# A change to a kernel

A Trainium2 kernel in Tile. Each change is traced through the code before it is run; then its result is given, and at the end why.

## The inputs

From the reference program:

~~~python
D_MODEL = 1024
BATCH = 1
SEQ = 1024
DEPTH = 1
D_RNN = D_MODEL
RNN_HEADS = 8
RNN_BLOCK = D_RNN // RNN_HEADS
RNN_CONV = 4
RG_C = 8.0
ATT_HEADS = 8
HEAD_DIM = 128
ATT_WIDTH = ATT_HEADS * HEAD_DIM
Q_BLOCK = 128
D_FF = 3 * D_MODEL
FFN_CONV = 3
EPS = 1e-6
IN_SPLITS = (D_RNN, D_RNN, ATT_WIDTH, ATT_WIDTH, ATT_WIDTH, D_MODEL, D_MODEL)
D_IN = sum(IN_SPLITS)
kernel_name = "hybrid_rglru_stickbreak_adaln_convffn"
_drawn_inputs = setup_inputs
def setup_inputs(seed: int = 0) -> dict:
    key = jax.random.key(seed)
    ks = jax.random.split(key, 24)
    n = jax.random.normal
    L, D = DEPTH, D_MODEL
    u = jax.random.uniform(ks[10], (L, D_RNN), minval=0.9, maxval=0.999)
    a0 = u ** (1.0 / RG_C)
    lam = jnp.log(a0) - jnp.log1p(-a0)
    return {
        "x": n(ks[0], (BATCH, SEQ, D), jnp.float32),
        "c": n(ks[1], (BATCH, D), jnp.float32),
        "ada_w": n(ks[2], (L, D, 6 * D), jnp.float32) * (0.5 * D ** -0.5),
        "ada_b": n(ks[3], (L, 6 * D), jnp.float32) * 0.01,
        "norm1_g": 1.0 + 0.05 * n(ks[4], (L, D), jnp.float32),
        "w_in": n(ks[5], (L, D, D_IN), jnp.float32) * D ** -0.5,
        "conv_w": n(ks[6], (L, RNN_CONV, D_RNN), jnp.float32) * RNN_CONV ** -0.5,
        "conv_b": n(ks[7], (L, D_RNN), jnp.float32) * 0.01,
        "rg_wa": n(ks[8], (L, RNN_HEADS, RNN_BLOCK, RNN_BLOCK), jnp.float32) * RNN_BLOCK ** -0.5,
        "rg_ba": n(ks[9], (L, D_RNN), jnp.float32) * 0.01,
        "rg_wx": n(ks[11], (L, RNN_HEADS, RNN_BLOCK, RNN_BLOCK), jnp.float32) * RNN_BLOCK ** -0.5,
        "rg_bx": n(ks[12], (L, D_RNN), jnp.float32) * 0.01,
        "rg_lambda": lam.astype(jnp.float32),
        "q_norm_g": 1.0 + 0.05 * n(ks[13], (L, HEAD_DIM), jnp.float32),
        "k_norm_g": 1.0 + 0.05 * n(ks[14], (L, HEAD_DIM), jnp.float32),
        "w_out": n(ks[15], (L, D, D), jnp.float32) * D ** -0.5,
        "norm2_g": 1.0 + 0.05 * n(ks[16], (L, D), jnp.float32),
        "ffn_up": n(ks[17], (L, D, 2 * D_FF), jnp.float32) * D ** -0.5,
        "ffn_conv_w": n(ks[18], (L, FFN_CONV, 2 * D_FF), jnp.float32) * FFN_CONV ** -0.5,
        "ffn_conv_b": n(ks[19], (L, 2 * D_FF), jnp.float32) * 0.01,
        "ffn_down": n(ks[20], (L, D_FF, D), jnp.float32) * D_FF ** -0.5,
    }
def setup_inputs(seed=0):
    import zlib
    import numpy as np
    out = dict(_drawn_inputs(seed))
    spreads = {}
    factors = {'ada_b': 2.856,
     'conv_b': 5.451,
     'rg_ba': 64.0,
     'rg_bx': 25.317,
     'q_norm_g': 8.0,
     'k_norm_g': 8.0,
     'ffn_conv_b': 8.0}
    for name, (base, spread) in spreads.items():
        noise = np.random.default_rng([zlib.crc32(name.encode()), seed]).standard_normal(out[name].shape)
        drawn = base * np.exp(spread * noise) if base else spread * noise
        out[name] = __import__('jax').numpy.asarray(drawn.astype(out[name].dtype))
    for name, factor in factors.items():
        out[name] = (out[name] * factor).astype(out[name].dtype)
    return out
~~~

## The kernel

This version passes the check below. Parts that the changes do not touch are left out, as marked.

~~~python
import math
from contextlib import ExitStack
import concourse.bass as bass
import concourse.tile as tile
from concourse import mybir
from concourse._compat import with_exitstack
from concourse.masks import make_identity
F32 = mybir.dt.float32
F32R = mybir.dt.float32r
I32 = mybir.dt.int32
BF16 = mybir.dt.bfloat16
AF = mybir.ActivationFunctionType
ALU = mybir.AluOpType
P = 128
S = 1024
D = 1024
NB = D // P
H2 = 512
HEADS = 8
DFF = 3072
NF = DFF // P
# ... lines 22 to 24 left out
COLS = [("g1", 8), ("cb", 8), ("ba", 8), ("bx", 8), ("lam", 8), ("g2", 8), ("gq", 1), ("gk", 1), ("cw", 32),
        ("ab", 48), ("fb", 48), ("fw", 144)]
BUFS = {"raw": 2, "wh": 4, "wl": 4, "pre": 4, "beta": 3, "sg": 4}
# ... lines 28 to 30 left out
def trunk(ctx, tc, x, x_t, c, cols, ada_t, w_in, rg_w, w_out, ffn_up, ffn_down, out):
# ... lines 32 to 35 left out
    tt = nc.vector.tensor_tensor
    stt = nc.vector.scalar_tensor_tensor
# ... lines 38 to 40 left out
    B = ctx.enter_context(tc.tile_pool(name="B", bufs=8))
    W = ctx.enter_context(tc.tile_pool(name="W", bufs=2))
    def atile(name):
        return A.tile([P, H2], F32R, tag="a", name=name)
    def btile(name):
        return B.tile([P, S], F32, tag="b", name=name)
    def lo_of(out_, full, hi_):
        return tt(out=out_, in0=full, in1=hi_.bitcast(F32), op=ALU.subtract)
    ident = cst.tile([P, P], F32, name="ident")
    make_identity(nc, ident)
    sel = W.tile([P, 4, P], F32, tag="raw", name="sel").rearrange("p k m -> p (k m)")[:, :256].rearrange("p (a b) -> p a b", a=16)
# ... lines 52 to 67 left out
    cb = one.enter_context(tc.tile_pool(name="cb", bufs=1)).tile([P, D], F32, name="cb")
    gqs = cst.tile([P, 1], F32, name="gqs")
    def rsqrt(pool, src, p, n, scale, name):
# ... lines 71 to 74 left out
        tsc(out=m, in0=src, scalar1=scale, scalar2=EPS, op0=ALU.mult, op1=ALU.add)
        tsc(out=y, in0=m.bitcast(I32), scalar1=1, scalar2=None, op0=ALU.logical_shift_right)
        tsc(out=y, in0=y, scalar1=-1.0, scalar2=float(0x5F3759DF), op0=ALU.mult, op1=ALU.add)
        cur = y.bitcast(F32)
        for _ in range(3):
            stt(out=t, in0=cur, scalar=-0.5, in1=cur, op0=ALU.mult, op1=ALU.mult)
            tt(out=t, in0=t, in1=m, op=ALU.mult)
            stt(out=r, in0=t, scalar=1.5, in1=cur, op0=ALU.add, op1=ALU.mult)
# ... lines 83 to 90 left out
    m1 = one.enter_context(tc.tile_pool(name="m1", bufs=1))
    def wsplit(w, j, n, name, ahead=AHEAD, lo_eng=None):
        kk = 4 // n
        parts = []
        with tc.high_priority(offset=ahead):
            for i in range(NB // kk):
                raw = W.tile([P, kk, n * P], F32, tag="raw", name=f"{name}r{i}", bufs=2)
                for b in range(n):
                    nc.sync.dma_start(raw[:, :, b * P:(b + 1) * P], w[j + b, :, kk * i:kk * i + kk, :])
                wh = W.tile([P, kk, n * P], F32R, tag="wh", name=f"{name}h{i}", bufs=4)
                wl = W.tile([P, kk, n * P], F32R, tag="wl", name=f"{name}l{i}", bufs=4)
                nc.scalar.copy(wh, raw)
                (lo_eng or nc.vector).tensor_tensor(out=wl, in0=raw, in1=wh.bitcast(F32), op=ALU.subtract)
                parts.append((wh, wl))
        return parts
    def dot(t, n):
        stt(out=t, in0=t, scalar=1.0, in1=cb, op0=ALU.mult, op1=ALU.mult, accum_out=mod[:, n:n + 1])
    def modulate(t, n):
        dot(t, n)
        tt(out=mod[:, n:n + 1], in0=mod[:, n:n + 1], in1=col("ab", n), op=ALU.add)
    def halves(t, hf):
        return t[:, hf * H2:(hf + 1) * H2]
    def gemm(acc, parts, hi, lo, hfs, ks=range(NB)):
        for k in ks:
            wh, wl = parts[k // 4]
            for i, (w, r) in enumerate(((wh, hi), (wh, lo), (wl, hi))):
# ... lines 117 to 121 left out
    def load_modulation(j):
        if j == 0:
            both = m1.tile([P, 2, D], F32, tag="vh", name="ada0")
# ... lines 125 to 127 left out
        elif j % 3 < 2:
            both = m1.tile([P, 2, D], F32, tag=("vh", "vl")[j % 3], name=f"ada{j}")
            nc.sync.dma_start(both, ada_t.rearrange("(n p) k -> p n k", p=P)[:, j:j + 9:8, :])
            sh, sc = both[:, 0], both[:, 1]
        else:
            sh = m1.tile([P, D], F32, tag="ah", name=f"ada{j}", bufs=2)
            sc = m1.tile([P, D], F32, tag="al", name=f"ada{8 + j}", bufs=2)
# ... lines 135 to 137 left out
    def scale_shift(j, sc, sh):
# ... lines 139 to 141 left out
        stt(out=s1[:, j:j + 1], in0=mod[:, 8 + j:9 + j], scalar=ab1[:, j:j + 1], in1=col("g1", j),
            op0=ALU.add, op1=ALU.mult)
        return tt(out=mod[:, j:j + 1], in0=mod[:, j:j + 1], in1=col("ab", j), op=ALU.add)
    def first_split(comp, rtag, htag, ltag, eng):
        parts = []
        for i in range(2):
            raw = (W if rtag == "raw" else m1).tile([P, 4, P], F32, tag=rtag, name=f"w{comp}_0r{i}", bufs=BUFS[rtag])
            nc.sync.dma_start(raw, w_in[comp * NB, :, 4 * i:4 * i + 4, :])
            wh = (W if htag == "wh" else m1).tile([P, 4, P], F32R, tag=htag, name=f"w{comp}_0h{i}", bufs=BUFS[htag])
            wl = (W if ltag == "wl" else m1).tile([P, 4, P], F32R, tag=ltag, name=f"w{comp}_0l{i}", bufs=BUFS[ltag])
            nc.scalar.copy(wh, raw)
            eng.tensor_tensor(out=wl, in0=raw, in1=wh.bitcast(F32), op=ALU.subtract)
# ... lines 154 to 169 left out
    xnT = [btile(f"xnT{j}") for j in range(NB)]
    for j in range(NB):
        nc.sync.dma_start(xnT[j], x_t[j * P:(j + 1) * P, :])
    nc.sync.dma_start(cb, c.broadcast_to((P, D)))
    ada0 = load_modulation(0)
    first_w = {3: first_split(3, "raw", "wh", "wl", nc.gpsimd)}
# ... lines 176 to 179 left out
    with tc.high_priority(offset=AHEAD):
        for j in range(NB):
            sq = m1.tile([P, S], F32, tag="y", name=f"sq{j}", bufs=2)
            if j in WHOLE:
                last = act(halves(sq, 0), halves(xnT[j], 0), AF.Square)
                tt(out=halves(sq, 1), in0=halves(xnT[j], 1), in1=halves(xnT[j], 1), op=ALU.mult)
                terms = [(tmp, sq)]
            else:
                sh = m1.tile([P, S], F32R, tag="ah", name=f"sh{j}", bufs=2)
                sl_ = m1.tile([P, S], F32R, tag="al", name=f"sl{j}", bufs=2)
# ... lines 190 to 192 left out
                else:
                    eng = nc.gpsimd if j % 2 == 0 else nc.vector
                    eng.tensor_tensor(out=sq, in0=xnT[j], in1=xnT[j], op=ALU.mult)
                lo_of(sl_, sq, sh)
                terms = [(sel2, sh), (sel2, sl_)]
            for n, (sel_, s_) in enumerate(terms):
                for t in range(NB):
                    mm(st, sel_[:, t], s_[:, t * P:(t + 1) * P], start=(j + t + n == 0),
# ... lines 201 to 207 left out
        act(t_, st, AF.Sqrt, scale=1.0 / D, bias=eps[:R2])
        tsc(out=m, in0=st, scalar1=1.0 / D, scalar2=EPS, op0=ALU.mult, op1=ALU.add)
        nc.vector.reciprocal(r, t_)
        stt(out=t_, in0=r, scalar=-0.5, in1=r, op0=ALU.mult, op1=ALU.mult)
        tt(out=t_, in0=t_, in1=m, op=ALU.mult)
        stt(out=r, in0=t_, scalar=1.5, in1=r, op0=ALU.add, op1=ALU.mult)
        nc.vector.tensor_copy(rr, r)
        split_done = lo_of(rr[32:R2], r[32:R2], rr[32:R2])
        rbs = m1.tile([P, S], F32, tag="y", name="rbs", bufs=2)
# ... lines 217 to 219 left out
        for hf in range(2):
            after = tt(out=halves(xnT[0], hf), in0=halves(xnT[0], hf), in1=rb[hf], op=ALU.mult)
            nc.scalar.copy(halves(rbs, hf), rb[hf])
# ... lines 223 to 225 left out
    for j in range(NB):
# ... lines 227 to 231 left out
        with tc.high_priority(offset=AHEAD):
            if j > 0:
                nc.gpsimd.tensor_tensor(out=xnT[j], in0=xnT[j], in1=rbs, op=ALU.mult)
            for hf in range(2):
                sl = halves(xnT[j], hf)
                hi[j][hf] = atile(f"hh{j}_{hf}")
                lo[j][hf] = atile(f"hl{j}_{hf}")
                for dst in (hi[j][hf], sl):
                    act(dst, sl, AF.Identity, bias=mod[:, j:j + 1], scale=s1[:, j:j + 1])
                last = lo_of(lo[j][hf], sl, hi[j][hf])
# ... lines 242 to 253 left out
    tt(out=ts_, in0=ts_, in1=tu, op=ALU.mult)
    tt(out=tz, in0=ts_, in1=ts_, op=ALU.mult)
    nc.vector.memset(tu, 1.0 / 17)
    for m in (15, 13, 11, 9, 7, 5, 3, 1):
        tt(out=tu, in0=tu, in1=tz, op=ALU.mult)
        nc.vector.tensor_scalar_add(tu, tu, 1.0 / m)
    tt(out=tu, in0=tu, in1=ts_, op=ALU.mult)
    tsc(out=tz, in0=lam, scalar1=-1.0, scalar2=0.0, op0=ALU.mult, op1=ALU.max)
    stt(out=sp8, in0=tu, scalar=2.0, in1=tz, op0=ALU.mult, op1=ALU.add)
# ... lines 263 to 266 left out
    dram = ctx.enter_context(tc.tile_pool(name="dr", bufs=1, space=bass.MemoryType.DRAM))
    ybd = dram.tile([HEADS, P, S], F32, name="ybd")
    gts = dram.tile([2, D], F32, name="gts")
    rkd = dram.tile([HEADS, S], F32, name="rkd")
    x2d = dram.tile([NB, P, D], F32, name="x2d")
    h2d = dram.tile([NB, P, H2], F32, name="h2d")
    yed = dram.tile([NF, P, S], F32, name="yed")
    td = dram.tile([NF, P, S], F32, name="td")
    def proj(comp, h, evac):
        parts = wsplit(w_in, comp * NB + h, 1, f"w{comp}_{h}") if h or comp not in first_acc else None
        for hf in range(2):
# ... lines 278 to 288 left out
    def squares(st, base, hf, acc, nm):
# ... lines 290 to 292 left out
        lo_of(sl_, sq, sh)
        for s_ in (sh, sl_):
            for t in range(4):
                row = base + 4 * hf + t
                mm(st, selr[:, row], s_[:, t * P:(t + 1) * P], start=(row == 0 and s_ is sh),
                   stop=(row == 15 and s_ is sl_))
    def qk(h):
# ... lines 300 to 305 left out
        qh = B.tile([P, S], F32R, tag="b", name=f"qh{h}")
        ql = B.tile([P, S], F32R, tag="b", name=f"ql{h}")
        def evac_q(hf, acc):
            act(halves(qh, hf), acc, AF.Identity, scale=gqs)
            stt(out=halves(ql, hf), in0=acc, scalar=gqs, in1=halves(qh, hf).bitcast(F32),
                op0=ALU.mult, op1=ALU.subtract)
# ... lines 312 to 314 left out
        with tc.high_priority(offset=AHEAD):
# ... lines 316 to 322 left out
            kh = B.tile([P, S], F32R, tag="b", name=f"kh{h}")
            kl = B.tile([P, S], F32R, tag="b", name=f"kl{h}")
            for hf in range(2):
                rb = m1.tile([P, H2], F32, tag="prr", name=f"rb{h}_{hf}", bufs=4)
                nc.sync.dma_start(rb, halves(rkd[h:h + 1], hf).broadcast_to((P, H2)))
                tt(out=kg[hf], in0=rb, in1=kg[hf], op=ALU.mult)
                nc.scalar.copy(halves(kh, hf), kg[hf])
                lo_of(halves(kl, hf), kg[hf], halves(kh, hf))
        return qh, ql, kh, kl, rkq
    def values(h):
        parts = wsplit(w_in, 4 * NB + h, 2, f"wv{h}")
        vh = m1.tile([P, NB, 2 * P], F32R, tag="vh", name=f"vh{h}")
        vl = m1.tile([P, NB, 2 * P], F32R, tag="vl", name=f"vl{h}")
        for tq in range(4):
            hf = tq // 2
            acc = pp.tile([P, H2], F32, tag="acc", name=f"accv{h}_{tq}", bufs=2)
            for k in range(NB):
                wh, wl = parts[k // 2]
                for t in range(2):
                    ts_ = slice((tq % 2 * 2 + t) * P, (tq % 2 * 2 + t + 1) * P)
                    for i, (r, w) in enumerate(((hi, wh), (hi, wl), (lo, wh))):
                        mm(acc[:, t * 2 * P:(t + 1) * 2 * P], r[k][hf][:, ts_], w[:, k % 2],
                           start=(k == 0 and i == 0 and t == 0),
                           stop=(k == NB - 1 and i == 2 and t == 1), skip_group_check=True)
            with tc.high_priority(offset=AHEAD):
                sl = slice(2 * tq, 2 * tq + 2)
                src = acc.rearrange("p (t d) -> p t d", t=2)
                nc.scalar.copy(vh[:, sl], src)
                lo_of(vl[:, sl], src, vh[:, sl])
        return vh, vl
    def attention(h, y, qh, ql, kh, kl, rkq, vt):
        vh, vl = vt
        d0 = (h % 2) * P
        for g in range(NB // 2):
# ... lines 357 to 359 left out
            for e in range(2):
# ... lines 361 to 364 left out
                for i in range((qb + 4) // 4 - 1, -1, -1):
                    k0 = i * H2
                    n = min(H2, wd - k0)
                    last = right is None
# ... lines 369 to 385 left out
                    nc.vector.tensor_tensor_scan(out=rev, data0=rev, data1=rev,
                                                 initial=1.0 if last else right,
                                                 op0=ALU.mult, op1=ALU.bypass)
                    right = st[:, 0:1]
                    last_tt = tt(out=beta[:, :n], in0=beta[:, :n], in1=st[:, 1:n + 1], op=ALU.mult)
# ... lines 391 to 395 left out
                    nc.scalar.copy(ah[i][:, :nk, e], src)
                    lo_of(al[i][:, :nk, e], src, ah[i][:, :nk, e])
            ada = m1.tile([P, D], F32, tag="ada", name=f"ada{h}_{g}")
# ... lines 399 to 401 left out
            py = pp.tile([P, H2], F32, tag="py", name=f"py{h}_{g}", bufs=1)
            nkb = 2 * g + 2
            for kb in range(nkb):
                e0 = 1 if kb == 2 * g + 1 else 0
                for i, (vv, aa) in enumerate(((vh, ah), (vh, al), (vl, ah))):
                    mm(py[:, e0 * P:2 * P], vv[:, kb, d0:d0 + P], aa[kb // 4][:, kb % 4, e0:2],
                       start=(kb == 0 and i == 0), stop=(kb == nkb - 1 and i == 2))
            nc.scalar.copy(y[:, 2 * g * P:(2 * g + 2) * P], py[:, :2 * P])
# ... lines 410 to 417 left out
    def gate_row(i):
# ... lines 419 to 421 left out
        row = m1.tile([P, P], F32, tag="rs_m", name=f"gt{i}r")[:NB]
        nc.vector.tensor_copy(row, ptr)
        nc.sync.dma_start(gts[i].rearrange("(t p) -> t p", p=P), row)
    for h in range(HEADS):
        y = m1.tile([P, S], F32, tag="y", name=f"yb{h}", bufs=2)
        qkh = qk(h)
        if h % 2 == 0:
            sg = gate_b(h)
            vt = values(h)
# ... lines 431 to 436 left out
        for hf in range(2):
            tt(out=halves(y, hf), in0=halves(y, hf), in1=sg[hf], op=ALU.mult)
        nc.sync.dma_start(ybd[h], y)
    early_ga = []
    for h in range(4):
        early_ga.append(btile(f"ga{h}"))
        proj(5, h, lambda hf, acc: act(halves(early_ga[-1], hf), acc, AF.Sigmoid))
    stt(out=s2, in0=mod[:, 32:40], scalar=1.0, in1=col("g2", 0, 8), op0=ALU.add, op1=ALU.mult)
# ... lines 445 to 447 left out
    def acc_tile(name):
        return fps.tile([P, S], F32, tag="acc", name=name, bufs=3)
    m3 = ctx.enter_context(tc.tile_pool(name="m3", bufs=2, side="right"))
    wo = [[None, None] for _ in range(NB)]
    with ExitStack() as both:
        wo1 = both.enter_context(tc.tile_pool(name="wo1", bufs=1))
        def wo_rows(k, tags=None):
            h_, l_ = [], []
            for hf in range(2):
                raw = W.tile([P, H2], F32, tag="raw", name=f"wor{k}_{hf}", bufs=2)
                nc.sync.dma_start(raw, w_out[k * P:(k + 1) * P, hf * H2:(hf + 1) * H2])
                for lst, nm in ((h_, "h"), (l_, "l")):
                    if tags:
                        tag, n = tags[len(h_) + len(l_)]
# ... lines 462 to 464 left out
                nc.scalar.copy(h_[hf], raw)
                lo_of(l_[hf], raw, h_[hf])
            wo[k] = (h_, l_)
        m2 = both.enter_context(tc.tile_pool(name="m2", bufs=2))
        def proj2(comp, h):
            parts = wsplit(w_in, comp * NB + h, 1, f"w{comp}_{h}")
            acc = acc_tile(f"acc{comp}_{h}")
            gemm([halves(acc, 0), halves(acc, 1)], parts, hi, lo, (0, 1))
            return acc
        def t2(tag, h, hf, dt=F32, bufs=2):
            return m2.tile([P, H2], dt, tag=tag, name=f"{tag}{h}_{hf}", bufs=bufs)
        order = [None]
        def act_next(*args, **kw):
            with tc.issue_after(order[0]) if order[0] is not None else ExitStack():
                order[0] = act(*args, **kw).ins
        def lru_head(h):
            acc = proj2(0, h)
            raw = m2.tile([P, 2, P], F32, tag="rg", name=f"rg{h}")
            nc.sync.dma_start(raw, rg_w[h])
            gh = m2.tile([P, 2, P], F32R, tag="rgh", name=f"rgh{h}")
            gl = m2.tile([P, 2, P], F32R, tag="rgl", name=f"rgl{h}")
            nc.scalar.copy(gh, raw)
            lo_of(gl, raw, gh)
            xcs = []
            with tc.high_priority(offset=AHEAD):
                for hf in range(2):
# ... lines 491 to 493 left out
                    for d in (1, 2, 3):
                        i0 = max(0, d - o)
                        stt(out=xc[:, i0:], in0=acc[:, o + i0 - d:o + H2 - d], scalar=col("cw", (3 - d) * NB + h),
                            in1=xc[:, i0:], op0=ALU.mult, op1=ALU.add)
                    xcs.append(xc)
            rs, is_ = [], []
            for hf in range(2):
                xh, xl = t2("xh", h, hf, F32R, 1), t2("xl", h, hf, F32R, 1)
                nc.gpsimd.tensor_scalar(out=xh, in0=xcs[hf], scalar1=1.0, scalar2=None, op0=ALU.mult)
                lo_of(xl, xcs[hf], xh)
                for i, (b, nm, lst) in enumerate((("ba", "r", rs), ("bx", "i", is_))):
# ... lines 505 to 508 left out
                    dst = t2(nm, h, hf)
                    act_next(dst, pg, AF.Sigmoid, bias=col(b, h))
                    lst.append(dst)
            ths = []
            for hf in range(2):
                th = t2("th", h, hf)
                act_next(th, rs[hf], AF.Tanh, scale=sp8[:, h:h + 1])
                tt(out=is_[hf], in0=is_[hf], in1=xcs[hf], op=ALU.mult)
                ths.append(th)
            return rs, is_, ths
        def lru_tail(h, rs, is_, ths):
            as_, hs = [], []
            for hf in range(2):
# ... lines 522 to 524 left out
                stt(out=th, in0=rs[hf], scalar=1.0, in1=th, op0=ALU.add, op1=ALU.mult)
                as_.append(a)
            for hf in range(2):
                act_next(ths[hf], ths[hf], AF.Sqrt)
                tt(out=is_[hf], in0=is_[hf], in1=ths[hf], op=ALU.mult)
                y = t2("hs", h, hf)
                nc.vector.tensor_tensor_scan(out=y, data0=as_[hf], data1=is_[hf],
                                             initial=0.0 if hf == 0 else hs[0][:, H2 - 1:H2],
                                             op0=ALU.mult, op1=ALU.add)
                hs.append(y)
            return hs
        def gate(comp, h, func):
            acc = proj2(comp, h)
            gs = []
            for hf in range(2):
                gs.append(t2(f"gate{comp}", h, hf))
                with tc.high_priority(offset=AHEAD):
                    act_next(gs[hf], halves(acc, hf), func)
            return gs
        gt1 = wo1.tile([P, D], F32, name="gt1", bufs=1)
        nc.sync.dma_start(gt1, gts[0:1].broadcast_to((P, D)))
        for h in range(HEADS):
            mix.append(btile(f"mix{h}"))
            nc.sync.dma_start(mix[h], ybd[h])
            head = lru_head(h)
            gelu = gate(1, h, AF.Gelu_apprx_tanh)
            hs = lru_tail(h, *head)
            ga = gate(5, h, AF.Sigmoid) if h >= len(early_ga) else [halves(early_ga[h], hf) for hf in range(2)]
            for g in (gelu, ga):
                for hf in range(2):
                    tt(out=hs[hf], in0=hs[hf], in1=g[hf], op=ALU.mult)
            for hf in range(2):
                tt(out=halves(mix[h], hf), in0=halves(mix[h], hf), in1=hs[hf], op=ALU.add)
# ... lines 558 to 561 left out
        for hf in range(2):
            for k in range(NB):
                mh[k][hf] = atile(f"mh{k}_{hf}")
                ml[k][hf] = atile(f"ml{k}_{hf}")
                nc.scalar.copy(mh[k][hf], halves(mix[k], hf))
                lo_of(ml[k][hf], halves(mix[k], hf), mh[k][hf])
                if hf == 0 and k < 4:
                    wo_rows(4 + k, [(("xh", 1), ("xl", 1), ("xc", 2), ("xc", 2)), (("r", 2), ("r", 2), ("th", 2), ("th", 2)),
                                    (("i", 2), ("i", 2), ("aa", 2), ("aa", 2)),
                                    (("gate1", 2), ("gate1", 2), ("gate5", 2), ("gate5", 2))][k])
        x2 = []
        def out_block(t):
            hf, ts_ = t // 4, slice((t % 4) * P, (t % 4 + 1) * P)
            xt = btile(f"x2_{t}")
            nc.sync.dma_start(xt, x[t * P:(t + 1) * P, :])
            acc = acc_tile(f"ao{t}")
            for k in range(NB):
                wh, wl = wo[k]
                for i, (m, w) in enumerate(((mh, wh), (mh, wl), (ml, wh))):
                    for nf in range(2):
                        mm(halves(acc, nf), m[k][hf][:, ts_], w[nf],
                           start=(k == 0 and i == 0), stop=(k == NB - 1 and i == 2))
            for nf in range(2):
                og = m2.tile([P, H2], F32, tag="hs", name=f"og{t}_{nf}")
                tt(out=og, in0=halves(acc, nf), in1=halves(gt1, nf), op=ALU.mult)
                tt(out=halves(xt, nf), in0=og, in1=halves(xt, nf), op=ALU.add)
            x2.append(xt)
            nc.sync.dma_start(x2d[t], xt)
            junk = m2.tile([P, D], BF16, tag="hs", name=f"junk2_{t}")
            ss = m3.tile([P, 1], F32, tag="ss", name=f"ss2_{t}")
            act(junk, xt, AF.Square, accum_out=ss)
            r2 = rsqrt(m3, ss, P, 1, 1.0 / D, f"r2_{t}")
            act(xt, xt, AF.Identity, scale=r2)
        def normed(hf, j, dsts):
            px = fps.tile([P, H2], F32, tag="px", name=f"px2{hf}_{j}", bufs=2)
            for u in range(4):
                nc.tensor.transpose(px[:, u * P:(u + 1) * P], x2[4 * hf + u][:, j * P:(j + 1) * P], ident)
            for dst in dsts:
                act(dst, px, AF.Identity, bias=mod[:, 24 + j:25 + j], scale=s2[:, j:j + 1])
        Bm = {n: ([None] * 4, [None] * 4) for n in range(1, 8)}
        for t in range(4):
            out_block(t)
# ... lines 604 to 614 stand in the diff
    H = ctx.enter_context(tc.tile_pool(name="H", bufs=24, reuse_waits="tile"))
    F = ctx.enter_context(tc.tile_pool(name="F", bufs=1, reuse_waits="tile"))
    fps = banks.enter_context(tc.tile_pool(name="ups", bufs=2, space=bass.MemoryType.PSUM, reuse_waits="tile"))
    def bank_tile(name):
# ... lines 619 to 653 stand in the diff
            ks = slice(k * P, (k + 1) * P)
# ... lines 655 to 664 stand in the diff
            product(banks_of[f][0], f, 1, True, True)
            nc.scalar.copy(halves(banks_of[f][1], 1), banks_of[f][0])
        else:
            es, bank = banks_of.pop(f)[1], bank_tile(f"e2_{f}")
            product(bank, f, 2, True, True)
            tt(out=halves(es, 0), in0=bank, in1=halves(es, 1), op=ALU.add)
# ... lines 671 to 677 stand in the diff
                cs[f, i] = btile(f"c{j}")
                act(cs[f, i], y, AF.Identity, bias=col("fb", j), scale=col("fw", 2 * 48 + j))
            else:
                stt(out=cs[f, i][:, d:], in0=y[:, :S - d], scalar=col("fw", (2 - d) * 48 + j), in1=cs[f, i][:, d:],
                    op0=ALU.mult, op1=ALU.add)
        def gate():
            act(cs[f, 0], cs[f, 0], AF.Gelu_apprx_tanh)
# ... lines 685 to 847 stand in the diff
        gt2 = F.tile([P, D], F32, tag="es", name="gt2", bufs=2)
        nc.sync.dma_start(gt2, gts[1:2].broadcast_to((P, D)))
        def down_load(f, part):
            t = in_turn("raw", f"dn{f}_{part}", F32, 2, 4)
            hf = part % 2
            if part < 2:
                nc.sync.dma_start(t, td[f][:, hf * H2:(hf + 1) * H2])
            else:
                nc.sync.dma_start(t, ffn_down[f * P:(f + 1) * P, hf * H2:(hf + 1) * H2])
                nc.gpsimd.tensor_tensor(out=t, in0=t, in1=halves(gt2, hf), op=ALU.mult)
            draws[f, part] = t
        def down_part(f, part):
            place = f % 7
            tile_ = htile if place in (1, 5, 6) else atile
            dparts[f, part] = tile_(f"d{part}h{f}"), tile_(f"d{part}l{f}")
            split(draws.pop((f, part)), *dparts[f, part])
        todo = [(f, part) for f in range(NF) for part in (0, 2, 3, 1)]
        at = [0, 0]
        def prepare(n, upto):
            for _ in range(n):
                if at[1] == len(todo) or todo[at[1]][0] >= upto:
                    return
                while at[0] < min(at[1] + 6, len(todo)):
                    down_load(*todo[at[0]])
                    at[0] += 1
                down_part(*todo[at[1]])
                at[1] += 1
        up(NF - 1, {1: [lambda: prepare(2, 1)], 2: [lambda: prepare(2, 1)], 3: [lambda: prepare(1, 2)],
                    4: [lambda: prepare(1, 2)], 5: [lambda: prepare(2, 2)], 6: [lambda: prepare(4, 3)],
# ... lines 877 to 884 stand in the diff
        def block_of(acc, t, f, nfs, first, last):
            hf, ts_ = t // 4, slice((t % 4) * P, (t % 4 + 1) * P)
            for i, (a, w) in enumerate(((0, 0), (0, 1), (1, 0))):
                for nf in nfs:
                    mm(halves(acc, nf), dparts[f, hf][a][:, ts_], dparts[f, 2 + nf][w], start=(first and i == 0),
                       stop=(last and i == 2))
        for g0 in range(0, NF, GRP):
            final = g0 + GRP == NF
            for hf in range(2):
                ts_of = range(4 * hf, 4 * hf + 4)
                accs = {t: fps.tile([P, S], F32, tag="d", name=f"ad{t}_{g0}", bufs=4) for t in ts_of}
                def close(t, cs_, acc):
                    tt(out=x2[t][:, cs_], in0=acc[:, cs_], in1=x2[t][:, cs_], op=ALU.add)
                    if final:
                        nc.sync.dma_start(out[t * P:(t + 1) * P, cs_], x2[t][:, cs_])
                if final and hf:
                    for t in ts_of:
                        for nfs in ((0, 1),) if t < NB - 2 else ((0,), (1,)):
                            for i in range(GRP):
                                block_of(accs[t], t, g0 + i, nfs, i == 0, i == GRP - 1)
                            close(t, slice(nfs[0] * H2, (nfs[-1] + 1) * H2), accs[t])
                else:
                    for i in range(GRP):
                        for t in ts_of:
                            block_of(accs[t], t, g0 + i, (0, 1), i == 0, i == GRP - 1)
                            if i == GRP - 1:
# ... lines 911 to 916 stand in the diff
                            prepare(4, g0 + GRP + 1)
def lay_out(inputs):
    import numpy as np
    def blocks(w):
        return w.reshape(NB, P, -1, P).transpose(2, 1, 0, 3)
    i = {name: np.asarray(a) for name, a in inputs.items()}
    names = {"g1": "norm1_g", "cb": "conv_b", "ba": "rg_ba", "bx": "rg_bx", "lam": "rg_lambda", "g2": "norm2_g",
             "gq": "q_norm_g", "gk": "k_norm_g", "cw": "conv_w", "ab": "ada_b", "fb": "ffn_conv_b", "fw": "ffn_conv_w"}
    x = i["x"][0]
    laid = {
        "x": x,
        "x_t": x.T,
        "c": i["c"],
        "cols": np.concatenate([i[names[n]].reshape(k, P) for n, k in COLS]).T,
        "ada_t": i["ada_w"][0].T,
        "w_in": blocks(i["w_in"][0]),
        "rg_w": np.stack([i["rg_wa"][0], i["rg_wx"][0]], axis=2),
        "w_out": i["w_out"][0],
        "ffn_up": blocks(i["ffn_up"][0]),
        "ffn_down": i["ffn_down"][0],
    }
    return {name: np.ascontiguousarray(a) for name, a in laid.items()}
def kernel(**inputs):
    import concourse.bacc as bacc
    from concourse.bass_utils import run_bass_kernel_spmd
    nc = bacc.Bacc("TRN2", target_bir_lowering=False, num_devices=1, dynamic_dma_scratch_size=2048)
    arrays, args = {}, []
    for name, a in lay_out(inputs).items():
        arrays[f"in_{name}_dram"] = a
        args.append(nc.dram_tensor(f"in_{name}_dram", a.shape, mybir.dt.from_np(a.dtype), kind="ExternalInput").ap())
    args.append(nc.dram_tensor("out_0_dram", (1, S, D), F32, kind="ExternalOutput").ap())
    with tile.TileContext(nc, schedule_with_timeline_sim=True) as tc:
        trunk(tc, *args)
    r = run_bass_kernel_spmd(nc, [arrays], core_ids=[0])
    return r.results[0]["out_0_dram"]
~~~

## The check

Each version is built for the chip and then run in the instruction-level simulator with its race detector on. The run must end, and the outputs must be finite and agree with the reference within bounds. A version can fail by a data race, a semaphore race, a deadlock, NaN or inf, wrong values, a read of memory that it has not written, or a refusal by the build. The simulator fills memory that was never written with NaN and refuses most reads of bytes that still belong to an earlier tile. Tile gives a tile its slot at its first write; tiles of one tag take their slots in the order in which the code first writes them, while other ready work may be reordered; a deadlock over slots is found when the kernel is built.

## Change 1, to the kernel above

~~~diff
--- before.py
+++ after.py
@@ -604,11 +604,40 @@
         for n, j0 in ((1, 0), (2, 4)):
             for i in range(4):
                 h_, l_ = atile(f"b{n}h{i}"), atile(f"b{n}l{i}")
-                hn = m3.tile([P, H2], F32, tag="hn", name=f"hn0_{j0 + i}")
+                hn = m3.tile([P, H2], F32, tag="hn", name=f"hn0_{j0 + i}", bufs=3)
                 normed(0, j0 + i, (hn, h_))
                 lo_of(l_, hn, h_)
                 nc.sync.dma_start(h2d[j0 + i], hn)
                 Bm[n][0][i], Bm[n][1][i] = h_, l_
+        def in_turn(tag, name, dt, n_w, n_f, count={}):
+            n = count[tag] = count.get(tag, -1) + 1
+            if n % (n_w + n_f) < n_w:
+                return W.tile([P, H2], dt, tag=tag, name=name, bufs=n_w)
+            return F.tile([P, H2], dt, tag=tag, name=name, bufs=n_f)
+        def part_tiles(f, n):
+            if n == 5:
+                return [F.tile([P, H2], F32R, tag=f"x1{a}", name=f"u{a}{f}_5", bufs=2) for a in "hl"]
+            return [in_turn(f"w{a}", f"u{a}{f}_{n}", F32R, 4, 1) for a in "hl"]
+        def split(full, h_, l_):
+            nc.scalar.copy(h_, full)
+            lo_of(l_, full, h_)
+        EARLY = 6
+        ups, ys, cs, raw, banks_of = {}, {}, {}, {}, {}
+        def piece(f, row, half):
+            return ffn_up[f + NF * row, :, 4 * half:4 * half + 4, :]
+        def blk(t):
+            return t.rearrange("p (k m) -> p k m", k=4)
+        def parts_of(f, n, key):
+            h_, l_ = part_tiles(f, n)
+            split(raw[f, key], h_, l_)
+            ups[f, n] = h_, l_
+        def early_weights(f, n):
+            t = raw[f, n] = W.tile([P, H2], F32, tag="raw", name=f"e{n}_{f}", bufs=2)
+            nc.sync.dma_start(blk(t), piece(f, 0, n - 1))
+            parts_of(f, n, n)
+        for f in range(2):
+            for n in (1, 2):
+                early_weights(f, n)
         for t in range(4, NB):
             out_block(t)
     banks.close()
@@ -619,35 +648,41 @@
         return fps.tile([P, H2], F32, tag="q", name=name, bufs=6)
     def htile(name, dt=F32R):
         return H.tile([P, H2], dt, tag="h", name=name)
-    def in_turn(tag, name, dt, n_w, n_f, count={}):
-        n = count[tag] = count.get(tag, -1) + 1
-        if n % (n_w + n_f) < n_w:
-            return W.tile([P, H2], dt, tag=tag, name=name, bufs=n_w)
-        return F.tile([P, H2], dt, tag=tag, name=name, bufs=n_f)
-    def part_tiles(f, n):
-        if n == 5:
-            return [F.tile([P, H2], F32R, tag=f"x1{a}", name=f"u{a}{f}_5", bufs=2) for a in "hl"]
-        return [in_turn(f"w{a}", f"u{a}{f}_{n}", F32R, 4, 1) for a in "hl"]
-    def split(full, h_, l_):
-        nc.scalar.copy(h_, full)
-        lo_of(l_, full, h_)
-    EARLY = 6
-    ORDER = (7, 6, 2, 5, 1, 3, 4)
-    ups, ys, cs, raw, banks_of = {}, {}, {}, {}, {}
-    def piece(f, row, half):
-        return ffn_up[f + NF * row, :, 4 * half:4 * half + 4, :]
-    def blk(t):
-        return t.rearrange("p (k m) -> p k m", k=4)
+    RAWS = {"R": 3, "Q": 2, "a": 2, "d": 2}
     def load(f, key, row, half):
-        t = F.tile([P, H2], F32, tag=f"raw{key}", name=f"{key}{f}", bufs=2)
-        nc.sync.dma_start(blk(t), piece(f, row, half))
-        raw[f, key] = t
+        raw[f, key] = F.tile([P, H2], F32, tag=f"raw{key}", name=f"{key}{f}", bufs=RAWS[key])
+        nc.sync.dma_start(blk(raw[f, key]), piece(f, row, half))
     def add(f, key, row, half):
         nc.gpsimd.dma_start(blk(raw[f, key]), piece(f, row, half), accum_op=ALU.add)
-    def parts_of(f, n, key):
-        h_, l_ = part_tiles(f, n)
-        split(raw[f, key], h_, l_)
-        ups[f, n] = h_, l_
+    def x1(f):
+        parts_of(f, 5, "R")
+        add(f, "R", 0, 0)
+    def x2_(f):
+        parts_of(f, 6, "R")
+        add(f, "R", 0, 1)
+    def x3(f):
+        parts_of(f, 7, "Q")
+    def x4(f):
+        parts_of(f, 3, "R")
+    def a11(f):
+        parts_of(f, 1, "Q")
+        add(f, "Q", 1, 0)
+    def a12(f):
+        parts_of(f, 2, "a")
+    def a22(f):
+        parts_of(f, 4, "d")
+    def load_r(f):
+        load(f, "R", 1, 0)
+        add(f, "R", 1, 1)
+    def load_q(f):
+        load(f, "Q", 0, 0)
+        if f < EARLY:
+            add(f, "Q", 1, 0)
+    def load_a(f):
+        if f >= EARLY:
+            load(f, "a", 0, 1)
+    def load_d(f):
+        load(f, "d", 1, 1)
     def product(bank, f, n, first, last):
         w = ups.pop((f, n))
         for k in range(4):
@@ -655,10 +690,6 @@
             for i, (a, b) in enumerate(((0, 0), (0, 1), (1, 0))):
                 mm(bank, w[a][:, ks], Bm[n][b][k], start=(first and k == 0 and i == 0),
                    stop=(last and k == 3 and i == 2), skip_group_check=True)
-    def early_weights(f):
-        for n, key in ((1, "Q"), (2, "a")):
-            load(f, key, 0, n - 1)
-            parts_of(f, n, key)
     def early(f, n):
         if n == 1:
             banks_of[f] = bank_tile(f"e1_{f}"), F.tile([P, S], F32, tag="es", name=f"es{f}", bufs=2)
@@ -671,7 +702,7 @@
             nc.sync.dma_start(yed[f], es)
     def conv_steps(f):
         if f < 0:
-            return {}
+            return [[]] * 5
         def taps(i, d):
             j, y = ((f, ys[f][0]), (NF + f, ys[f][1]))[i]
             if d == 0:
@@ -685,163 +716,131 @@
         def finish():
             tt(out=cs[f, 0], in0=cs[f, 0], in1=cs[f, 1], op=ALU.mult)
             nc.sync.dma_start(td[f], cs[f, 0])
-        return {1: [lambda: taps(0, 0), lambda: taps(0, 1)], 2: [lambda: taps(0, 2), lambda: taps(1, 0), lambda: taps(1, 1)],
-                3: [lambda: taps(1, 2)], 4: [gate], 5: [finish]}
+        return [[lambda: taps(0, 0), lambda: taps(0, 1)], [lambda: taps(0, 2), lambda: taps(1, 0)],
+                [lambda: taps(1, 1)], [gate, lambda: taps(1, 2)], [finish]]
+    def begin(f):
+        if f >= NF:
+            return
+        bx = bank_tile(f"bx{f}")
+        if f < EARLY:
+            yg = btile(f"yg{f}")
+            nc.sync.dma_start(yg, yed[f])
+            product(bx, f, 6, True, False)
+            yv = btile(f"yv{f}")
+            tt(out=halves(yv, 0), in0=bx, in1=halves(yg, 1), op=ALU.add)
+        else:
+            yg, yv = btile(f"yg{f}"), None
+            product(bx, f, 1, True, False)
+            nc.scalar.copy(halves(yg, 1), bx)
+        begun[f] = bx, yg, yv
     def up(f, extra={}):
-        was_early = f < EARLY
-        if was_early:
-            yg = ys_early.pop(f)
-        else:
-            yg = first_bank[1]
-        yv = btile(f"yv{f}")
+        is_early = f < EARLY
+        bx, yg, yv = begun.pop(f)
+        if yv is None:
+            yv = btile(f"yv{f}")
         ys[f] = yg, yv
         p1, u, v = halves(yg, 1), halves(yv, 0), halves(yv, 1)
+        by = bank_tile(f"by{f}")
         conv_ = conv_steps(f - 1)
-        bank = {}
-        if not was_early:
-            bank["x"] = first_bank[0]
-        nxt = f + 1 < NF
-        for slot, n in enumerate(ORDER, 1):
+        if not is_early:
+            order = (7, 6, 2, 5, 0, 3, 4)
+            todo = {1: [(a12, f)], 2: [(load_q, f + 2)], 3: [(a11, f + 1)], 4: [(x4, f), (x1, f + 1)],
+                    5: [(a22, f), (load_r, f + 3), (load_a, f + 1)], 6: [(x3, f + 1), (load_d, f + 1)], 7: [(x2_, f + 1)]}
+            conv_ = dict(enumerate(conv_, 1))
+        else:
+            order = (7, 5, 0, 3, 4)
+            if f + 1 < EARLY:
+                todo = {1: [(x2_, f + 1)], 2: [(x4, f)], 3: [(a22, f)] + [(x1, f + 2)] * (f + 2 < EARLY), 4: [], 5: [(x3, f + 1)]}
+            else:
+                todo = {1: [(a11, f + 1)], 2: [(x4, f), (x1, f + 1)], 3: [(a22, f)], 4: [(x3, f + 1)], 5: [(x2_, f + 1)]}
+            todo[2] = todo[2] + [(load_q, f + 2)]
+            todo[3] = todo[3] + [(load_r, f + 3), (load_a, f + 1)]
+            todo[4] = todo[4] + [(load_d, f + 1)]
+            conv_ = dict(enumerate(conv_, 1))
+        def total(dst, bank):
+            if is_early:
+                tt(out=dst, in0=bank, in1=p1, op=ALU.add)
+            else:
+                nc.scalar.copy(dst, bank)
+        for slot, n in enumerate(order, 1):
             if n == 7:
-                bank["y"] = bank_tile(f"by{f}")
-                product(bank["y"], f, 7, True, False)
+                product(by, f, 7, True, False)
             elif n == 6:
-                if was_early:
-                    bank["x"] = bank_tile(f"bx{f}")
-                product(bank["x"], f, 6, was_early, False)
-            elif n == 2 and not was_early:
-                bank["z"] = bank_tile(f"bz{f}")
-                product(bank["z"], f, 2, True, True)
+                product(bx, f, 6, False, False)
+            elif n == 2:
+                bz = bank_tile(f"bz{f}")
+                product(bz, f, 2, True, True)
             elif n == 5:
-                product(bank["x"], f, 5, False, False)
-            elif n == 1 and nxt and f + 1 >= EARLY:
-                first_bank[:] = bank_tile(f"bx{f + 1}"), btile(f"yg{f + 1}")
-                product(first_bank[0], f + 1, 1, True, False)
+                product(bx, f, 5, False, False)
+            elif n == 0:
+                begin(f + 1)
             elif n == 3:
-                product(bank["x"], f, 3, False, True)
+                product(bx, f, 3, False, True)
             elif n == 4:
-                product(bank["y"], f, 4, False, True)
-            if slot == 1 and not was_early:
-                parts_of(f, 2, "a")
-            elif slot == 2 and f + 2 < NF:
-                load(f + 2, "Q", 0, 0)
-                if f + 2 < EARLY:
-                    add(f + 2, "Q", 1, 0)
-            elif slot == 3 and nxt and f + 1 >= EARLY:
-                parts_of(f + 1, 1, "Q")
-                add(f + 1, "Q", 1, 0)
-            elif slot == 4:
-                parts_of(f, 3, "R")
-                if nxt:
-                    parts_of(f + 1, 5, "R")
-                    add(f + 1, "R", 0, 0)
-                if f + 2 < NF:
-                    load(f + 2, "R", 1, 0)
-                    add(f + 2, "R", 1, 1)
-            elif slot == 5:
-                parts_of(f, 4, "d")
-                if nxt and f + 1 >= EARLY:
-                    load(f + 1, "a", 0, 1)
-                if f + 2 < NF:
-                    load(f + 2, "d", 1, 1)
-            elif slot == 6 and nxt:
-                parts_of(f + 1, 7, "Q")
-            elif slot == 7 and nxt:
-                parts_of(f + 1, 6, "R")
-                add(f + 1, "R", 0, 1)
+                product(by, f, 4, False, True)
+            for do, g in todo.get(slot, ()):
+                if g < NF:
+                    do(g)
             if n == 6:
-                if was_early:
-                    tt(out=u, in0=bank["x"], in1=p1, op=ALU.add)
-                else:
-                    nc.scalar.copy(u, bank["x"])
-            elif n == 2 and not was_early:
-                tt(out=halves(yg, 0), in0=bank["z"], in1=p1, op=ALU.add)
+                total(u, bx)
+            elif n == 2:
+                tt(out=halves(yg, 0), in0=bz, in1=p1, op=ALU.add)
             elif n == 5:
-                if was_early:
-                    tt(out=v, in0=bank["x"], in1=p1, op=ALU.add)
-                else:
-                    nc.scalar.copy(v, bank["x"])
-                tt(out=v, in0=bank["y"], in1=v, op=ALU.subtract)
-            elif n == 1 and nxt and f + 1 >= EARLY:
-                nc.scalar.copy(halves(first_bank[1], 1), first_bank[0])
+                total(v, bx)
+                tt(out=v, in0=by, in1=v, op=ALU.subtract)
             elif n == 3:
-                if was_early:
-                    tt(out=p1, in0=bank["x"], in1=p1, op=ALU.add)
-                else:
-                    nc.scalar.copy(p1, bank["x"])
+                total(p1, bx)
             elif n == 4:
-                tt(out=u, in0=bank["y"], in1=u, op=ALU.subtract)
+                tt(out=u, in0=by, in1=u, op=ALU.subtract)
             for do in conv_.get(slot, ()):
                 do()
             for do in extra.get(slot, ()):
                 do()
-            if slot == 4 and f + 1 < EARLY:
-                ys_early[f + 1] = btile(f"yg{f + 1}")
-                nc.sync.dma_start(ys_early[f + 1], yed[f + 1])
-    first_bank, ys_early = [None, None], {}
+    begun = {}
     b11, b12, b22 = ([htile(f"n{n}_{i}", F32) for i in range(4)] for n in (11, 12, 22))
     b21 = [F.tile([P, H2], F32, tag="raw", name=f"n21_{i}", bufs=4) for i in range(4)]
     def keep(n, i, full, tile_):
         Bm[n][0][i], Bm[n][1][i] = tile_(f"b{n}h{i}"), tile_(f"b{n}l{i}")
         split(full, Bm[n][0][i], Bm[n][1][i])
     with tc.high_priority(offset=AHEAD):
-        for f in range(2):
-            early_weights(f)
         for i in range(4):
             nc.sync.dma_start(b11[i], h2d[i])
             nc.sync.dma_start(b21[i], h2d[4 + i])
+        for f in range(3):
+            load_r(f)
+    t3 = [None] * 4
     def second_half(i):
         normed(1, i, (b12[i],))
         normed(1, 4 + i, (b22[i],))
-        tt(out=b11[i], in0=b11[i], in1=b12[i], op=ALU.subtract)
-        tt(out=b12[i], in0=b12[i], in1=b22[i], op=ALU.subtract)
-        keep(7, i, b12[i], htile)
-        t2_ = m3.tile([P, H2], F32, tag="hn", name=f"t2_{i}")
-        stt(out=t2_, in0=b22[i], scalar=-1.0, in1=b11[i], op0=ALU.mult, op1=ALU.subtract)
-        keep(6, i, t2_, atile)
-        tt(out=b21[i], in0=b21[i], in1=t2_, op=ALU.add)
+        t3[i] = m3.tile([P, H2], F32, tag="hn", name=f"t3_{i}", bufs=3)
+        tt(out=t3[i], in0=b12[i], in1=b22[i], op=ALU.subtract)
+        tt(out=b12[i], in0=b11[i], in1=b12[i], op=ALU.subtract)
+        tt(out=b11[i], in0=t3[i], in1=b11[i], op=ALU.subtract)
+        nc.gpsimd.dma_start(b21[i], b11[i], accum_op=ALU.add)
+    def early_part(q):
+        if q < 2 * EARLY:
+            early_weights(q // 2, q % 2 + 1)
+    plan = {3: [lambda: keep(7, 0, t3[0], htile)], 4: [lambda: keep(7, 1, t3[1], htile)],
+            5: [lambda: keep(7, 2, t3[2], htile), lambda: x1(0)],
+            6: [lambda: keep(7, 3, t3[3], htile), lambda: keep(6, 0, b11[0], atile), lambda: keep(6, 1, b11[1], atile)],
+            7: [lambda: keep(6, 2, b11[2], atile), lambda: keep(6, 3, b11[3], atile), lambda: keep(5, 0, b12[0], atile)],
+            8: [lambda: keep(5, 1, b12[1], atile), lambda: x2_(0), lambda: load_q(0)],
+            9: [lambda: keep(5, 2, b12[2], atile), lambda: keep(5, 3, b12[3], atile), lambda: load_d(0), lambda: x1(1)],
+            10: [lambda: keep(3, 0, b22[0], htile), lambda: keep(3, 1, b22[1], htile), lambda: x3(0), lambda: load_q(1)],
+            11: [lambda: keep(3, 2, b22[2], htile), lambda: keep(3, 3, b22[3], htile), lambda: keep(4, 0, b21[0], htile),
+                 lambda: keep(4, 1, b21[1], htile)],
+            12: [lambda: keep(4, 2, b21[2], htile), lambda: keep(4, 3, b21[3], htile)]}
     with tc.manual_schedule():
-        steps = [lambda f=f, n=n: early(f, n) for f in range(EARLY) for n in (1, 2)]
-        for s_, do in enumerate(steps):
-            do()
-            if s_ % 2 == 0 and s_ // 2 + 2 < EARLY:
-                early_weights(s_ // 2 + 2)
+        for s_ in range(2 * EARLY + 1):
+            if s_ < 2 * EARLY:
+                early(s_ // 2, s_ % 2 + 1)
+                early_part(s_ + 4)
+            else:
+                begin(0)
             if 2 <= s_ < 6:
                 second_half(s_ - 2)
-            if s_ == 5:
-                load(0, "R", 1, 0)
-                add(0, "R", 1, 1)
-            if s_ == 6:
-                for i in range(4):
-                    keep(5, i, b11[i], atile)
-            elif s_ == 7:
-                parts_of(0, 5, "R")
-                add(0, "R", 0, 0)
-                load(1, "R", 1, 0)
-                add(1, "R", 1, 1)
-                for i in range(2):
-                    keep(3, i, b22[i], htile)
-            elif s_ == 8:
-                load(0, "Q", 0, 0)
-                add(0, "Q", 1, 0)
-                for i in range(2, 4):
-                    keep(3, i, b22[i], htile)
-            elif s_ == 9:
-                for i in range(2):
-                    keep(4, i, b21[i], htile)
-                load(0, "d", 1, 1)
-                load(1, "d", 1, 1)
-            elif s_ == 10:
-                parts_of(0, 7, "Q")
-                load(1, "Q", 0, 0)
-                add(1, "Q", 1, 0)
-                for i in range(2, 4):
-                    keep(4, i, b21[i], htile)
-            elif s_ == 11:
-                parts_of(0, 6, "R")
-                add(0, "R", 0, 1)
-                ys_early[0] = btile("yg0")
-                nc.sync.dma_start(ys_early[0], yed[0])
+            for do in plan.get(s_, ()):
+                do()
         for f in range(NF - 1):
             up(f)
         dparts, draws = {}, {}
@@ -877,8 +876,7 @@
                     7: [lambda: prepare(4, 4)]})
         banks.close()
         fps = ctx.enter_context(tc.tile_pool(name="dps", bufs=4, space=bass.MemoryType.PSUM, reuse_waits="tile"))
-        for do in [d for s_ in conv_steps(NF - 1).values() for d in s_]:
-            do()
+        last_conv = conv_steps(NF - 1)
         for t in range(NB):
             x2[t] = btile(f"x3_{t}")
             nc.sync.dma_start(x2[t], x2d[t])
@@ -911,6 +909,8 @@
                                 close(t, slice(0, S), accs[t])
                         if g0 + hf == 0:
                             prepare(4, GRP + 1)
+                            for do in last_conv[i - 1] if i else ():
+                                do()
                         elif hf == 1:
                             prepare(4, g0 + GRP + 2 + i)
                         elif i == 0:
~~~

### Trace

1. The hunks, in order.
- Hunk 1 (604): `hn` goes from 2 to 3 bufs. `in_turn`, `part_tiles`, `split`, `piece`, `blk`, `parts_of` and `early_weights` move inside the `both` block. Four early weight tiles are split before `out_block(4..7)`, with raws in `W` tag `raw`.
- Hunk 2 (619): `RAWS` gives `rawR` 3 bufs. New helpers are `x1`, `x2_`, `x3`, `x4`, `a11`, `a12`, `a22`, `load_r/q/a/d`.
- Hunk 3 (655): the old `early_weights` is removed.
- Hunk 4 (671): `conv_steps` returns a list of five lists.
- Hunk 5 (685): new `begin(f)`, rewritten `up`, reordered `second_half`, and a `plan` for s_ = 3..12. Tags touched include `q`, `b`, `h`, `a`, `wh`, `wl`, `x1h/l`, `hn` and the raw tags.
- Hunk 6 (877): the final convolution is no longer run before the `x3_{t}` loads; it is only built as `last_conv`.
- Hunk 7 (911): `last_conv[i - 1]` runs inside the down loop at g0 = 0, hf = 0.

2. Hunk 1: is `F` used before it exists? `in_turn` reaches `F` only when `n % 5 == 4`. The four calls (f = 0, 1; n = 1, 2) give counts 0..3 for each of `wh` and `wl`, so all go to `W`. This closes on `if n % (n_w + n_f) < n_w`.

3. Space: `hn` adds 2 KiB and `rawR` 2 KiB. In the up phase the visible tags come to A 64 (32 tiles, inferred from hi and lo), B 32, W 20, H 48, F 18+8+8+4+8 = 46, and hn 6: 216 KiB, or 221,184 bytes. The constants pool and the small `m3` tags come on top. The active 224 KiB is 229,376 bytes, and the call sets `dynamic_dma_scratch_size=2048`, leaving 227,328 if that is the reserve. The remaining 6,144 bytes must hold `cols` (328 x 4 = 1,312), `ident` (512), `mod` (192) and lesser tiles. No printed line exceeds it; the pool of constants is partly left out.

4. Hunk 5, algebra. With B blocks 11, 12, 21, 22: `t3 = b12 - b22`; `b12 = b11 - b12`; `b11 = t3 - b11 = B12 - B22 - B11`; and the accumulating DMA makes `b21 = B21 + (B12 - B22 - B11)`. The old code kept the same four operands: 7 = B12-B22, 5 = B11-B12, 6 = -B22-(B11-B12), 4 = B21 plus that. Is the accumulating DMA legal? The Trainium skill's DMA page ties per-element accumulation to the GpSimd queue, and `nc.gpsimd.dma_start(b21[i], b11[i], accum_op=ALU.add)` uses it, SBUF to SBUF with no cast. Tile orders it against the load of `b21` and the later `keep(4, ...)`.

5. `hn` slots: `t3[3]` is written at s_ = 5 and can take the slot of `t3[0]`, read by `keep(7, 0, ...)` at s_ = 3. No cycle.

6. `h` slots, 24: b11, b12, b22 use 12 and keep 7 uses 8, making 20. Keep 3 at s_ = 10 takes 4 free slots, then the four of b11, last read by keep 6 at s_ = 6, 7 and the DMA. Keep 4 takes those of b12 (keep 5, done at s_ = 9) and b22 (keep 3, done at s_ = 11). Closed.

7. `wh`/`wl`, five slots per letter. Count 12 is `x2_(0)` at s_ = 8, whose predecessor five back is early part 7, consumed at s_ = 7. In `up(0)`: x2_(1) = 14, x4(0) = 15, a22(0) = 16, x3(1) = 17; predecessors 9, 10, 11, 12 were all consumed (12 by `begin(0)`). In `up(6)`: a12 = 39 follows a11(6) = 34, consumed in `begin(6)`; a11(7) = 40 follows x4(5) = 35; x4(6) = 41 follows a22(5) = 36; a22(6) = 42 follows x3(6) = 37, consumed at slot 1; x3(7) = 43 follows x2_(6) = 38, consumed at slot 2; x2_(7) = 44 follows a12(6) = 39, consumed at slot 3. Closed.

8. Raw tags. R has 3: f = 0, 1, 2 are loaded first, and `load_r(3)` comes in `up(0)` slot 3 after `x4(0)` in slot 2. Q has 2: `load_q(2)` follows `x3(0)`. For f = 6, `load_q(6)` in `up(4)` skips the add; `a11(6)` in `up(5)` splits A11 and then adds A21 for `x3(6)`. `rawa` and `rawd` are loaded one `up` ahead and consumed in the next. `x1(2)` in `up(0)` slot 3 follows product 5 of f = 0 in slot 2. Closed.

9. PSUM: at most bx(f), by(f), bz(f) and bx(f+1) are live, four of six `q` slots. Each bank has one start and one stop: bx runs 6, 5, 3 (early) or 1, 6, 5, 3; by runs 7, 4. Mid-group reads are synchronised, which the Trainium skill's PSUM page allows.

10. `b` slots in the early `up(f)`: at `begin(f+1)` in slot 3, live tiles are yg(f), yv(f), yv(f-1), c0 and c1 of f-1, and the new yg, yv: 7 of 8. yg(f-1) ended with `taps(0, 2)` in slot 2, and the c tiles of f-2 ended with `finish` and its store. Slots come from the free pool, so this holds.

11. Hunk 6, same tag. The pool is `tc.tile_pool(name="B", bufs=8)` and every `btile` has tag `b`. When `up(23)` returns, `conv_steps(22)` has finished (slot 5), so its c tiles can go. Still pending are yg(23) and yv(23), because `ys[23]` is read only by the taps of `conv_steps(23)`. Previously those taps ran here, before the `x3` loads. Now `last_conv = conv_steps(NF - 1)` only builds lambdas.

12. The next code is `x2[t] = btile(f"x3_{t}")` and `nc.sync.dma_start(x2[t], x2d[t])` for t = 0..7: eight first writes in tag `b`. Six slots can become free (8 minus yg23 and yv23), enough for x3_0..x3_5. x3_6 needs yg(23) or yv(23) released.

13. Can that release happen first? yg(23) is released after `taps(0, 0)`, `taps(0, 1)`, `taps(0, 2)`. `taps(0, 0)` does `cs[f, i] = btile(f"c{j}")` and writes it, so it needs its own `b` slot. It stands after x3_7 in code order, and tiles of one tag are first written in code order. Hence x3_6 waits for the taps, and the taps' c23 waits behind x3_6 and x3_7.

14. Could an `x3` tile be released early to break this? Each is read and rewritten by `close`, `tt(out=x2[t][:, cs_], in0=acc[:, cs_], in1=x2[t][:, cs_], op=ALU.add)`, for every g0, the last being the final group. None is free before the end, while `last_conv` runs at g0 = 0, hf = 0, from i = 1, before the first `close` at i = GRP - 1 or in the same last trip. Demand is 8 + 2 + 2 = 12 tiles against 8 slots, and even the two c tiles alone cannot fit beside eight live `x3`. The cycle is independent of timing.

15. Hunk 7 otherwise: five lists indexed by i - 1 need GRP ≤ 6; the value of `GRP` is left out. td[23] is stored by `finish` and loaded only when f = 23 is prepared, which would be ordered through DRAM. This does not relieve step 13.

16. Weighing: no printed line of the rewritten products, weight rings, PSUM banks or Strassen operands shows a fault. The moved final convolution makes a certain slot cycle in tag `b`: x3_6 waits on yg23/yv23, whose last readers need c tiles queued behind it. The forecast is that the build reports a deadlock over slots.

Verdict before the run: it deadlocks (chance of passing: 4 in 100).

### Result

The version deadlocked.

~~~text
DeadlockException: Deadlock detected!
Tile x3_6_13381 (needed by I-13382, InstDMACopy from kernel.py::882) is waiting for a slot of tag 'b' of pool 'B' (bufs=8); all of that tag's slots are held by x3_0_13369, x3_1_13371, x3_2_13373, x3_3_13375, x3_4_13377, x3_5_13379, yg23_13084, yv23_13145.
If the tiles on a line above must be live at the same time, raise bufs= for their tag or give some of them another tag.
  line 948, in kernel: with tile.TileContext(nc, schedule_with_timeline_sim=True) as tc:
~~~

## Trying a fix

Steps 12 to 14 found this fault: x3_6 waits in the tag 'b' of pool 'B' (bufs=8), held by x3_0 to x3_5, yg23 and yv23. The repair keeps `last_conv` in the loop and loads each half's four `x3` tiles when that half begins.

~~~diff
--- before.py
+++ after.py
@@ -878,7 +878,4 @@
         fps = ctx.enter_context(tc.tile_pool(name="dps", bufs=4, space=bass.MemoryType.PSUM, reuse_waits="tile"))
         last_conv = conv_steps(NF - 1)
-        for t in range(NB):
-            x2[t] = btile(f"x3_{t}")
-            nc.sync.dma_start(x2[t], x2d[t])
         def block_of(acc, t, f, nfs, first, last):
             hf, ts_ = t // 4, slice((t % 4) * P, (t % 4 + 1) * P)
@@ -891,4 +888,8 @@
             for hf in range(2):
                 ts_of = range(4 * hf, 4 * hf + 4)
+                if g0 == 0:
+                    for t in ts_of:
+                        x2[t] = btile(f"x3_{t}")
+                        nc.sync.dma_start(x2[t], x2d[t])
                 accs = {t: fps.tile([P, S], F32, tag="d", name=f"ad{t}_{g0}", bufs=4) for t in ts_of}
                 def close(t, cs_, acc):
~~~

During the first half, x3_0 to x3_3, yg23, yv23 and the two tiles of the last convolution fill exactly eight slots. Those last four end with the taps and the store in `finish`, before x3_4 to x3_7 are written. `GRP` is left out but likely 6, from the `f % 7` places, so all five lists run before the second half. A value fault or race in the rewritten products, which the failed build hid, is the main remaining risk. Chance of passing: 84 in 100.

The patched version passed the check.

The pass confirms the build, values and race check in the simulator; the patched version was not run on a chip. The patch cures the fault, keeping the convolution in the loop but giving up loading x3_4 to x3_7 ahead of the first half. "fill exactly eight slots" overstates the need: `taps(0, 2)` ends yg23 before c47's first write, so at most seven must be live. `GRP` was guessed.

## Why change 1 failed

Tiles of one tag are first written in code order, as the rules of the check state. A tile whose last reader must first write another tile of that tag cannot give up its slot to a write that stands ahead of both. Before the change, the removed loop over `conv_steps(NF - 1)` stood before the `x3` loads, so the taps' own tiles were first in turn.

On a chip. The build stops while the instructions are being ordered, so no program exists and nothing reaches a chip.

The trace in hindsight. Steps 11 to 13 decided it. Step 14 holds: its 12 counts every tile involved, of which at most 11 must be live together, which still exceeds 8. One number is false: step 3's "328 x 4 = 1,312" recounts as 8 x 6 + 2 + 32 + 48 + 48 + 144 = 322, so 1,288 bytes. The space that step 3 left open does fit, since the patched version built. Step 15's "GRP ≤ 6" is half the condition: below 6 the last list would not run, so the pass of the patched version bears out 6.

To carry over. When a block that is the last reader of pooled tiles moves later, go through the first writes of their tag in code order and count the tiles that must be live at each one that it now follows and at each of its own.
